# A change to a kernel

A Trainium2 kernel in raw Bass. Each change is traced through the code before it is run; then its result is given, and at the end why.

## The inputs

From the reference program:

~~~python
D_MODEL = 1024
BATCH = 1
SEQ = 256
DEPTH = 2
N_HEADS = 16
HEAD_DIM = D_MODEL // N_HEADS
N_KV_GROUPS = 4
HEADS_PER_GROUP = N_HEADS // N_KV_GROUPS
N_BRANCH = 3
CMP_LEN = 32
CMP_STRIDE = 16
CMP_HIDDEN = 4 * HEAD_DIM
SLC_LEN = 64
SLC_TOP_N = 16
WINDOW = 512
Q_BLOCK = 64
D_FF = 2816
CONV_WIDTH = 3
RMS_EPS = 1e-6
NEG_INF = -1e30
FORCE_SCORE = 1e30
CHUNK = 64
D_RWKV = D_MODEL // 2
RWKV_HEAD = 64
RWKV_HEADS = D_RWKV // RWKV_HEAD
LORA_W = 64
LORA_A = 64
LORA_V = 32
LORA_G = 160
RWKV_GN_EPS = 64e-5
D_MLSTM = D_MODEL // 2
MLSTM_HEADS = 4
MLSTM_HEAD = D_MLSTM // MLSTM_HEADS
CONV_W = 4
MLSTM_NORM_EPS = 1e-5
D_FF_2 = ((8 * D_MODEL // 3 + 255) // 256) * 256
NORM_EPS = 1e-6
HALF = 0.5
RW_SPLITS = (D_RWKV, D_RWKV, D_RWKV, LORA_W, LORA_A, LORA_G)
ML_SPLITS = (D_MLSTM, D_MLSTM, D_MLSTM, D_MLSTM, MLSTM_HEADS, MLSTM_HEADS)
N_RW_IN = 3 * D_RWKV + LORA_W + LORA_A + LORA_G
N_ML_IN = 4 * D_MLSTM + 2 * MLSTM_HEADS
N_GATE = 2 * D_MODEL
def setup_inputs(seed=0):
    out = dict(first_inputs(seed))
    for name, value in second_inputs(seed + 1).items():
        if name != "x":
            out[name + "_2"] = value
    return out
def setup_inputs(seed=0):
    import zlib
    import numpy as np
    out = dict(_drawn_inputs(seed))
    spreads = {}
    factors = {'kv_ada_b': 7.822,
     'rw_w_up_2': 3.368,
     'rw_a0_2': 4.443,
     'rw_k_k_2': 2.786,
     'rw_gn_w_2': 4.45,
     'rw_gn_b_2': 8.0,
     'vres_bias_2': 64.0,
     'ml_conv_b_2': 8.0,
     'ml_i_bias_2': 64.0,
     'ml_norm_w_2': 4.163,
     'ffn2_norm_2': 2.909,
     'vres_down_2': 8.0,
     'vres_up_2': 8.0}
    for name, (base, spread) in spreads.items():
        noise = np.random.default_rng([zlib.crc32(name.encode()), seed]).standard_normal(out[name].shape)
        drawn = base * np.exp(spread * noise) if base else spread * noise
        out[name] = jnp.asarray(drawn.astype(out[name].dtype))
    for name, factor in factors.items():
        out[name] = (out[name] * factor).astype(out[name].dtype)
    return out
~~~

## The kernel

This version passes the check below. Parts that the changes do not touch are left out, as marked.

~~~python
from contextlib import ExitStack
import numpy as np
import concourse.bass as bass
from concourse import mybir
P = 128
TOK = 256
D = 1024
KC = D // P
TILE_COLS = 256
TILE = KC * TILE_COLS
RING = 3
SLOTS = 3
# ... lines 13 to 17 left out
NH, NG, DH = 16, 4, 64
N_CMP, CMP_LEN, CMP_STRIDE = 15, 32, 16
MOD_COLS = 72 + 72 + 16
ADA_TILES = MOD_COLS * P // TILE_COLS
CH = 64
# ... lines 23 to 25 left out
RH, MH = 8, 4
LEVELS = 6
# ... lines 28 to 37 left out
    at, out = 0, {}
# ... lines 39 to 64 left out
    def __init__(self, kind, at, mod=None, gain=None, source=None, rhs=None, layer=None, riders=()):
        self.kind, self.mod, self.gain, self.source, self.rhs, self.layer = kind, mod, gain, source, rhs, layer
        self.riders = list(riders)
        self.tile, self.half, self.front = at["tile"], at["half"], at["front"]
        self.norm, self.pre, self.turn, self.sums = at["norm"], at["pre"], at["turn"], at["sums"]
# ... lines 70 to 80 left out
        self.pe, self.vec, self.act, self.pool = (steps(f"{mixer}_{e}") for e in ("pe", "vec", "act", "pool"))
# ... lines 82 to 87 left out
    at = dict(tile=0, half=0, turn=0, sums=0, front=0, norm=0, pre=0, post=0, update=0, ffn=0, branch=0, scaled=0)
# ... lines 89 to 95 left out
        st.tiles, n = [], at["tile"]
# ... lines 97 to 159 left out
    def step(self, name):
        assert self.names[self.made] == name, (name, self.names[self.made])
        self.made += 1
        return self.sem, 1
    def at(self, name):
        return self.sem, self.value[name]
# ... lines 166 to 179 left out
def attention_steps():
    pe = ["scores0", "scores1", "turned0_0", "values0", "turned1_0", "cmp_scores"]
    vec = ["biased0_0", "biased0_1", "biased1_0", "biased1_1", "q3", "cmp_added", "cmp_scaled", "cmp_min", "cmp_centred",
           "cmp_masked", "cmp_sum", "cmp_floor", "gates", "cmp_gate", "cmp_inv", "pc", "pt1_1"]
    act = ["exp0_0", "exp0_1", "pt0_0", "exp1_0", "exp1_1", "pt1_0", "cmp_exp"]
    for s in range(1, 17):
# ... lines 186 to 190 left out
        act += [f"pt{s}_0"] * (1 < s < 16) + [f"hi{s - 1}"] + [f"exp{s + 1}_{r}" for r in range(2)] * (s < 15)
    return dict(attention_tensor=pe, attention_vector=vec, attention_scalar=act)
def mlstm_steps():
    pe = ["g_turned", "M_spread", "em_spread"] + [f"scores{i}" for i in range(8)] + [f"sums{hd}" for hd in range(MH)]
    vec = ["mu_rest", "li", "xf", "minus_abs", "lf", "F", "g_row", "M_row", "F_plus_M"]
    for p in range(4):
        vec += [f"tap{i}_{j}" for i in (2, 1) for j in (2 * p, 2 * p + 1)] + ["g_col"] * (p == 0)
    vec += [f"gap{i}" for i in range(8)] + [f"{n}{i}" for i in range(8) for n in ("sw", "masked")]
# ... lines 199 to 202 left out
def rwkv_steps(l):
    pe = ["w", "a", "g"] + ["vg"] * l + ["kk_norm", "rk_sum"]
    act = ["lora_w", "lora_tail", "lora_g", "sig_w", "a", "g_taken0", "g_taken1"] + ["vg"] * l + [
        "E_prev", "kk_sq", "kk_ln0", "kk_ln1", "kk_rstd0", "kk_rstd1", "E_inv", "E"]
    vec = ["lora_zero", "one_minus_ka", "lora_tail", "L", "L_prev", "ka", "kk_raw0", "kk_raw1", "kk_raw2", "kk_raw3", "k_mixed",
# ... lines 208 to 234 stand in the diff
    vec += ["gn_centred0", "gn_centred1"] + [f"{n}{j}" for n in ("gn", "with_bonus", "y_a") for j in range(4)] + ["ya_lo"]
    return {f"rwkv{l}_pe": pe, f"rwkv{l}_act": act, f"rwkv{l}_vec": vec, f"rwkv{l}_pool": ["S0"]}
# ... lines 237 to 240 left out
def build(nc, consts_d, vecs_d, c_d, x_d, last_d, cmp_d, lora_d, weights_d, row_d, out_d):
    with ExitStack() as ctx:
        def sb(name, cols, dtype=F32):
            return ctx.enter_context(nc.sbuf_tensor(name, [P, cols], dtype))
        def sem(name):
            return ctx.enter_context(nc.semaphore(name))
# ... lines 247 to 251 left out
        act_t, silu_t = sb("act_t", 2 * TOK), sb("silu_t", 2 * TOK)
        act_hi, act_lo = sb("act_hi", 2 * TOK, F32R), sb("act_lo", 2 * TOK, F32R)
# ... lines 254 to 260 stand in the diff
            a, n = CONST[name]
            return consts[:, a:a + n]
# ... lines 263 to 265 left out
        def tiles(t, n=KC, w=TOK):
# ... lines 267 to 271 left out
        def carve(start, *dims):
            n = int(np.prod(dims))
            assert start + n <= 23296, (start, n)
            v = work[:, start:start + n]
            if len(dims) == 2:
                v = v.rearrange("p (a b) -> p a b", a=dims[0])
            if len(dims) == 3:
                v = v.rearrange("p (a b c) -> p a b c", a=dims[0], b=dims[1])
            if len(dims) == 4:
                v = v.rearrange("p (a b c d) -> p a b c d", a=dims[0], b=dims[1], c=dims[2])
            return v
# ... lines 283 to 286 left out
        def quad(b):
            return bank[b][:, :].rearrange("p (a t) -> p a t", a=4)
# ... lines 289 to 310 left out
        root_ready, turned = sem("root_ready"), sem("turned")
# ... lines 312 to 334 left out
        blocks = carve(8192, 2, 16, NG * N_CMP)
# ... lines 336 to 355 left out
        y_a = carve(C0 + 3072, 4, TOK)
        lora = carve(C0 + 4096, 4, 512)
        kap, rho = carve(C0 + 4096, 4, TOK), carve(C0 + 5120, 4, TOK)
        khat, bhat = carve(C0 + 6144, 4, TOK), carve(C0 + 7168, 4, TOK)
        kap_rho = carve(C0 + 4096, 2, 4, TOK)
        u_b = carve(C0 + 8192, 8, TOK)
        C1 = C0 + 10240
# ... lines 363 to 366 left out
        y_hi = sb("y_hi", 4 * TOK, F32R)[:, :].rearrange("p (j t) -> p j t", j=4)
        y_lo = [t[:, :].rearrange("p (j t) -> p j t", j=2) for t in (act_hi, act_lo)]
# ... lines 369 to 383 stand in the diff
        block = ctx.enter_context(nc.Block())
# ... lines 385 to 406 left out
        def _(pe):
# ... lines 408 to 413 left out
            def mm(out, lhsT, rhs, start, stop, skip=False):
                return nc.tensor.matmul(out, lhsT, rhs, start=start, stop=stop, skip_group_check=skip)
# ... lines 416 to 425 left out
            def turn(st):
# ... lines 427 to 433 left out
                for o in range(2):
                    for t in range(2):
                        pe.wait_ge(x_scaled[t], 2 * st.turn + o + 1)
                        for j in range(4 * o, 4 * o + 4):
                            ins = nc.tensor.transpose(chunk(st, j)[:, t * P:(t + 1) * P],
                                                      xs[:, 2 * t + o, j % 4 * P:(j % 4 + 1) * P], K("ident"))
                            if t == 1:
                                ins.then_inc(turned, 1)
# ... lines 442 to 479 left out
                nc.tensor.transpose(bank[SPARE][0:8, 0:P], post_gain[:, 8 * i:8 * i + 8], K("ident")
                                    ).then_inc(row_turned, 1)
# ... lines 482 to 568 left out
            def nsa(st):
                def scores(s):
# ... lines 571 to 578 left out
                    for br in range(2):
                        for r in range(2):
                            rows_ = slice(r * DH, (r + 1) * DH)
# ... lines 582 to 680 left out
                            ins = nc.tensor.transpose(quad(1)[0:120, i, :], pc[:, at:at + 120], K("ident"))
# ... lines 682 to 727 left out
            def mix(st):
# ... lines 729 to 732 left out
                        ins = nc.tensor.transpose(bank[7][:, c * P:(c + 1) * P], rows[:, 0, c * P:(c + 1) * P], K("ident"))
# ... lines 734 to 755 left out
                def m_sums(p):
# ... lines 757 to 760 left out
                    for hd in (2 * p, 2 * p + 1):
                        pe.wait_ge(*M.vec.at(f"masked{2 * hd + 1}"))
# ... lines 763 to 866 left out
                rows_of = [slice(0, CH), slice(CH, P)]
# ... lines 868 to 1000 stand in the diff
                lin_half(st, 1, 1)
                pe.wait_ge(*R.act.at("gn_squares"))
                for j in range(4):
                    ins = mm(half(2 + j // 2, j % 2), K("blk"), e2[:, j, :], True, True)
# ... lines 1005 to 1034 left out
        def _(act):
            def fn(out, in_, f, bias=0.0, scale=1.0, **kw):
                return nc.scalar.activation(out, in_, f, bias=bias, scale=scale, **kw)
            at_half = [0, 0]
            def hi(q, turn=0):
# ... lines 1040 to 1043 left out
                fn(w_hi[q % SLOTS][:, :], ring[n % RING][:, c * HALF:(c + 1) * HALF], ACT.Copy).then_inc(hi_ready, 1)
# ... lines 1045 to 1057 left out
            def square(st, p, src):
                if p >= 2:
                    act.wait_ge(squares_ready, 4 * st.norm + p - 1)
                fn(piece(sq, 2 + p % 2), src, ACT.Square, accum_out=ss[:, p:p + 1]).then_inc(squares_ready, 1)
            def root(st, t):
                act.wait_ge(inv_ready, 2 * st.norm + t + 1)
                fn(rs[:, t:t + 1], ms[:, t:t + 1], ACT.Sqrt, scale=float(D)).then_inc(root_ready, 1)
# ... lines 1065 to 1071 left out
            def norm(st):
# ... lines 1073 to 1079 left out
                for t in range(2):
# ... lines 1081 to 1083 left out
                    fn(xs[:, t, :], piece(x, t), ACT.Identity, scale=rs[:, 0:1]).then_inc(x_scaled[0], 1)
# ... lines 1085 to 1089 left out
            def parts_of_h(st):
# ... lines 1091 to 1095 left out
                for j in range(KC):
                    if st.kind == "norm":
                        act.wait_ge(turned, chunk_turned(st, j))
                    full = whole(st)
                    if st.mod is None:
                        scale, bias = V(st.gain, j), 0.0
                    else:
                        scale, bias = pre_gain[:, 8 * q + j:8 * q + j + 1], mods[:, sh + j:sh + j + 1]
                    if j in full:
                        fn(y3[:, j, :], chunk(st, j), ACT.Identity, scale=scale, bias=bias).then_inc(h_full, 1)
# ... lines 1106 to 1222 left out
            def mix(st):
# ... lines 1224 to 1294 left out
                fn(small[:, 0:1], m_o[:, 1, 0:1], ACT.Copy).then_inc(*M.act.step("sig_o0"))
# ... lines 1296 to 1298 left out
                fn(small[:, 0:1], m_o[:, 3, 0:1], ACT.Copy).then_inc(*M.act.step("sig_o1"))
# ... lines 1300 to 1317 left out
                for i in range(2):
                    fn(g_up[:, 2 * i:2 * i + 2, :], pair(6 + i), ACT.Copy).then_inc(*R.act.step(f"g_taken{i}"))
# ... lines 1320 to 1330 left out
                fn(bc_e[:, :, :], bc_e[:, :, :], ACT.Exp, scale=-1.0).then_inc(*M.act.step("inv"))
                go(27)
                act.wait_ge(*R.vec.at("L_prev"))
                fn(e6[:, :, :], e6[:, :, :], ACT.Exp, scale=-EXP_MINUS_HALF).then_inc(*R.act.step("E_prev"))
# ... lines 1335 to 1358 left out
                for i in range(2):
                    act.wait_ge(*M.act.at(f"var_ln{i}"))
                    fn(sw[:, 2 * i:2 * i + 2, :], sw[:, 2 * i:2 * i + 2, :], ACT.Exp, scale=-0.5
# ... lines 1362 to 1366 left out
                fn(e7[:, :, :], e5[:, :, :], ACT.Exp, scale=EXP_MINUS_HALF).then_inc(*R.act.step("E_inv"))
                act.wait_ge(*R.pe.at("rk_sum"))
                fn(e8[:, :, :], e5[:, :, :], ACT.Exp, scale=-EXP_MINUS_HALF).then_inc(*R.act.step("E"))
# ... lines 1370 to 1372 left out
                fn(y_hi[:, :, :], y_b[:, :, :], ACT.Copy).then_inc(*M.act.step("yb_hi"))
                go(38)
                take(17, u_b[:, 2:4, :], ACT.Sigmoid)
                go(40)
                take(18, u_b[:, 4:6, :], ACT.Sigmoid)
# ... lines 1378 to 1421 stand in the diff
                take(0)
                advance(st.half + 5)
                act.wait_ge(*R.pe.at("gn_var"))
                for i in range(2):
                    fn(e3[:, 2 * i:2 * i + 2, :], pair(2 + i), ACT.Ln, bias=GN_EPS, scale=1.0 / CH
                       ).then_inc(*R.act.step(f"gn_ln{i}"))
                for i in range(2):
                    act.wait_ge(*R.act.at(f"gn_ln{i}"))
                    fn(e3[:, 2 * i:2 * i + 2, :], e3[:, 2 * i:2 * i + 2, :], ACT.Exp, scale=-0.5
# ... lines 1431 to 1436 left out
                fn(y_hi[:, :, :], y_a[:, :, :], ACT.Copy).then_inc(*R.act.step("ya_hi"))
# ... lines 1438 to 1444 left out
            for st in PLAN:
# ... lines 1446 to 1457 left out
                elif st.kind == "lin4":
# ... lines 1459 to 1461 left out
                    else:
                        act.wait_ge(half_used, st.half - 4)
                        for j in range(KC):
                            act.wait_ge(u_ready, 4 * st.branch - 4 + j // 2 + 1)
                            fn(hi3[:, j, :], u[:, j, :], ACT.Copy).then_inc(h_hi_ready, 1)
# ... lines 1467 to 1481 left out
        def _(pool):
# ... lines 1483 to 1492 left out
            for st in PLAN:
# ... lines 1494 to 1510 left out
                elif st.kind == "mix":
# ... lines 1512 to 1516 left out
                    nc.gpsimd.memset(S[:, :, :], 0.0).then_inc(*R.pool.step("S0"))
        @block.vector
        def _(dve):
            tt, ts_, stt = nc.vector.tensor_tensor, nc.vector.tensor_scalar, nc.vector.scalar_tensor_tensor
            cp = nc.vector.tensor_copy
# ... lines 1522 to 1754 left out
            def kv(st):
                for t in range(4):
# ... lines 1757 to 1759 left out
                    for gi in range(2):
                        g = 2 * (t % 2) + gi
                        for r in range(2):
                            rows_ = slice(r * DH, (r + 1) * DH)
                            src = half(FRONT[f % 2], gi).rearrange("p (m b r) -> p r b m", b=8, r=2)
# ... lines 1765 to 1780 left out
                for br in range(2):
# ... lines 1782 to 1784 left out
                    for c in range(2):
                        src = half(FRONT[f % 2], c).rearrange("p (g d) -> p g d", g=NG)
# ... lines 1787 to 1793 left out
            def compressed():
                dve.wait_ge(*kv_pool.at("zero_cmp"))
                dve.wait_ge(*kv_pe.at("compressed"))
                for r in range(2):
                    rows_ = slice(r * DH, (r + 1) * DH)
# ... lines 1799 to 1805 left out
            def nsa(st):
# ... lines 1807 to 1856 left out
                both, heads_ = (P, 2, NH, N_CMP), (P, 2 * NH, N_CMP)
# ... lines 1858 to 1907 left out
            def mix(st):
# ... lines 1909 to 2015 left out
                cp(lora_in[32:64, 3, :], zp[32:64, 14, :]).then_inc(*Rv.step("lora_tail"))
# ... lines 2017 to 2029 left out
                tt(e6[:, :, :], e5[:, :, :], e1[:, :, :], ALU.subtract).then_inc(*Rv.step("L_prev"))
# ... lines 2031 to 2053 left out
                tt(zk, zk, e8[:, :, :], ALU.mult).then_inc(*Rv.step("k_mixed"))
# ... lines 2055 to 2064 left out
                tt(e8[:, :, :], zr, zk, ALU.mult).then_inc(*Rv.step("rk"))
                go(31)
                dve.wait_ge(*Rv.at("rk"))
                for j in range(4):
                    ts_(e8[:, j, :], e8[:, j, :], V(f"rk{l}", j), None, ALU.mult).then_inc(*Rv.step(f"rk{j}"))
# ... lines 2070 to 2088 left out
                if l == 0:
                    cp(vf, zv).then_inc(*Rv.step("v_mixed"))
                else:
                    dve.wait_ge(*R.act.at("vg"))
                    tt(e1[:, :, :], vf, zv, ALU.subtract).then_inc(*Rv.step("v_gap"))
# ... lines 2094 to 2107 left out
                for i in range(2):
                    o = slice(2 * i, 2 * i + 2)
                    ins = tt(y_lo[i], y_b[:, o, :], y_hi[:, o, :].bitcast(F32), ALU.subtract)
# ... lines 2111 to 2115 left out
                    tt(bonus[:, 2 * i:2 * i + 2, :], pair(2 + i), zp[:, 8 + 2 * i:10 + 2 * i, :], ALU.mult
                       ).then_inc(*Rv.step(f"bonus{i}"))
# ... lines 2118 to 2125 stand in the diff
                go(41)
                dve.wait_ge(*Rv.at("b"))
                dve.wait_ge(*Rv.at("kap"))
                tt(bhat[:, :, :], e4[:, :, :], e7[:, :, :], ALU.mult).then_inc(*Rv.step("bhat"))
                for i in range(4):
# ... lines 2131 to 2133 left out
                    dve.wait_ge(front_taken, f)
                    d = u_b[:, 2 * i:2 * i + 2, :]
# ... lines 2136 to 2151 stand in the diff
                    d = flat(X_t, T)
                    dve.wait_ge(*Rv.at(f"AB1_{T}"))
                    tt(d, flat(AB, T)[:, :, 0:CH], level(0), ALU.mult).then_inc(*Rv.step(f"Xt_off_{T}"))
                    dve.wait_ge(*Rv.at(f"Xt_off_{T}"))
                    tt(d, idn, d, ALU.subtract).then_inc(*Rv.step(f"X_t0_{T}"))
                go(46)
# ... lines 2158 to 2192 stand in the diff
                dve.wait_ge(*R.pe.at("gn_mean"))
                for i in range(2):
                    d = y_a[:, 2 * i:2 * i + 2, :]
                    stt(out=d, in0=pair(i), scalar=-1.0 / CH, in1=d, op0=ALU.mult, op1=ALU.add
# ... lines 2197 to 2199 left out
                for j in range(4):
                    stt(out=y_a[:, j, :], in0=y_a[:, j, :], scalar=V(f"gnw{l}", j), in1=e3[:, j, :], op0=ALU.mult,
                        op1=ALU.mult).then_inc(*Rv.step(f"gn{j}"))
                advance(st.half + 6)
                for j in range(4):
                    dve.wait_ge(*Rv.at(f"gn{j}"))
                    stt(out=y_a[:, j, :], in0=y_a[:, j, :], scalar=V(f"gnb{l}", j), in1=bonus[:, j, :], op0=ALU.add,
                        op1=ALU.add).then_inc(*Rv.step(f"with_bonus{j}"))
                advance(st.half + 7)
                for j in range(4):
                    dve.wait_ge(*Rv.at(f"with_bonus{j}"))
                    tt(y_a[:, j, :], y_a[:, j, :], g_up[:, j, :], ALU.mult).then_inc(*Rv.step(f"y_a{j}"))
# ... lines 2212 to 2230 left out
            for st in PLAN:
# ... lines 2232 to 2259 left out
                elif st.kind == "lin4":
                    src = conv_y if st.rhs == "conv_y" else u
# ... lines 2262 to 2281 left out
    for lv in range(LEVELS):
# ... lines 2283 to 2429 left out
~~~

## The check

Each version is built for the chip and then run in the instruction-level simulator with its race detector on. The run must end, and the outputs must be finite and agree with the reference within bounds. A version can fail by a data race, a semaphore race, a deadlock, NaN or inf, wrong values, a read of memory that it has not written, or a refusal by the build. The simulator fills memory that was never written with NaN and refuses most reads of bytes that still belong to an earlier tile.

## Change 1, to the kernel above

~~~diff
--- before.py
+++ after.py
@@ -208,27 +208,31 @@
            "rk", "rk0", "rk1", "rk2", "rk3", "kk_floor0", "kk_floor1", "kk"] + ["v_gap", "v_gated"] * l + [
         "v_mixed", "b", "kap", "bonus0", "bonus1", "rho", "P", "khat", "bhat"]
     halves = range(2)
-    pe += [f"AB{r}_{T}" for T in halves for r in halves] + [f"turned{i}_0" for i in range(4)] + ["X0t_0", "X0t_1"]
-    act += [f"tok{i}_0" for i in range(4)] + ["X0_0", "X0_1"]
+    pe += [f"AB{r}_{T}" for T in halves for r in halves] + [f"turned{i}_0" for i in range(3)]
+    pe += ["X0t_0", "turned3_0", "X0t_1"]
+    act += [f"tok{i}_0" for i in range(3)] + ["X0_0", "tok3_0", "X0_1"]
     for T in halves:
         vec += [f"AB0_{T}", f"AB1_{T}", f"Xt_off_{T}", f"X_t0_{T}"]
-    extra_pe = {1: (["KK0_0", "KK1_0"], ["turned0_1", "turned1_1"]), 2: (["turned2_1", "turned3_1"], ["KK0_1", "KK1_1"]),
-                3: (["AV_0"], ["AV_1"])}
-    extra_act = {1: ([], ["tok0_1", "tok1_1"]), 2: (["tok2_1", "tok3_1"], []), 3: (["AV_0"], ["AV_1"])}
+    extra_pe = {1: (["KK0_0", "KK1_0"], ["turned0_1"]), 2: (["turned1_1"], ["turned2_1"]),
+                3: (["KK0_1", "KK1_1"], ["turned3_1"]), 4: (["AV_0"], ["AV_1"])}
+    extra_act = {1: ([], ["tok0_1"]), 2: (["tok1_1"], ["tok2_1"]), 3: ([], ["tok3_1"]), 4: (["AV_0"], ["AV_1"])}
     for lv in range(1, LEVELS):
         first, last = extra_pe.get(lv, ([], []))
         pe += [f"U{lv}_{T}" for T in halves] + first + [f"D{lv}_{T}" for T in halves]
         pe += [f"Tr{lv}_{T}" for T in halves] * (lv < LEVELS - 1) + last
         first, last = extra_act.get(lv, ([], []))
         act += first + [f"Xt{lv}_{T}" for T in halves] * (lv < LEVELS - 1) + last
-        vec += [f"U{lv}_{T}" for T in halves] + ["KK0_1", "KK1_1"] * (lv == 3)
-        vec += [f"X{lv}_{T}" if lv < LEVELS - 1 else f"X_t{lv}_{T}" for T in halves] + ["KK0_0", "KK1_0"] * (lv == 1)
-    for T in halves:
-        pe += [f"W_{T}", f"XK_{T}"]
-        act += [f"W_{T}", f"XK_{T}"]
+        vec += [f"U{lv}_{T}" for T in halves]
+        vec += [f"X{lv}_{T}" if lv < LEVELS - 1 else f"X_t{lv}_{T}" for T in halves]
+        vec += [f"KK{e}_{lv // 2}" for e in halves] * (lv in (1, 3))
+    for name in ("W", "XK"):
+        pe += [f"{name}_{T}" for T in halves]
+        act += [f"{name}_{T}" for T in halves]
     for c in range(4):
         pe += [f"SA{c}", f"dS{c}"] + [f"y{c // 2}"] * (c % 2)
-        vec += [f"san{c}", f"S_sum{c}", f"S{c + 1}"] + ["y0"] * (c == 2) + ["y1"] * (c == 3)
+        vec += [f"san{c}", f"S_sum{c}", f"S{c + 1}"]
+    vec += ["y1"]
+    act += ["y0"]
     pe += ["gn_mean", "gn_var"]
     act += ["gn_squares", "gn_ln0", "gn_ln1", "gn_rstd0", "gn_rstd1"]
     act += ["ya_hi"]
@@ -254,7 +258,8 @@
         mods, pre_gain, post_gain = sb("mods", MOD_COLS), sb("pre_gain", 56), sb("post_gain", 48)
         v_first = sb("v_first", 4 * TOK)
         work = sb("work", 23296)
-        bank = [ctx.enter_context(nc.psum_tensor(f"bank{i}", [P, 512], F32)) for i in range(8)]
+        banks = ctx.enter_context(nc.psum_tensor("bank", [P, 8 * 512], F32))
+        bank = [banks[:, i * 512:(i + 1) * 512] for i in range(8)]
         FRONT, SPARE = (4, 5), 6
         cond = v_first
         def K(name):
@@ -369,15 +374,21 @@
         e1, e2, e3, e4, e5, e6, e7, e8 = (carve(C1 + 1024 * i, 4, TOK) for i in range(8))
         lora_in = carve(C1 + 8192, 4, TOK)
         def by_chunk(t):
-            return t.rearrange("p (c j t) -> p c j t", c=4, j=4)
-        AB, KK = carve(C1, 4, 4, 2 * CH), carve(C1 + 2048, 4, 4, 2 * CH)
+            return t.rearrange("p (T e i h t) -> p T e i h t", T=2, e=2, i=2, h=2)
+        def two(b, c, n=TOK):
+            return banks[:, b * 512:(b + 2) * 512].rearrange("p (e c) -> p e c", e=2)[:, :, c:c + n]
+        AB, KK = by_chunk(carve(C1, 2048)), by_chunk(carve(C1 + 2048, 2048))
         X, X_t, U, av, sa_neg = (by_chunk(carve(C1 + 4096 + 1024 * i, 1024)) for i in range(5))
         xkt, wneg = X, U
         tok = [by_chunk(t[:, 1024 * i:1024 * (i + 1)]) for t in (y, sq) for i in range(2)]
-        S = act_t[:, 0:256].rearrange("p (j v) -> p j v", j=4)
+        S = act_t[:, 0:256].rearrange("p (e h v) -> p e h v", e=2, h=2)
         small, mu_rest, row8 = sb("small", 64), sb("mu_rest", 16), sb("row8", P)
         ss, ms, rs, root_of = small[:, 48:52], small[:, 52:54], small[:, 54:56], small[:, 56:57]
         row = sq[:, 0:D]
+        def y_bank(e):
+            return bank[6 + e].rearrange("p (T h t) -> p T h t", T=2, h=2)
+        def pair_rows(t, e):
+            return t.rearrange("p (h e) (T t) -> p e T h t", e=2, T=2)[:, e]
         sgate = carve(C0 + 6144, 8, TOK)
         br_t = carve(C0 + 4096, 2, 2, TOK)
         u = sq3
@@ -868,133 +879,160 @@
                 gst = PLAN[PLAN.index(st) + 1]
                 def tk(c):
                     return slice(c * CH, (c + 1) * CH)
-                def blocks(T):
-                    return [(ci, j, r) for ci in range(2) for j in range(4) for r in range(2)]
-                def at(b, ci, j, r):
-                    return bank[b][rows_of[r], (4 * ci + j) * CH:(4 * ci + j + 1) * CH]
+                def blocks():
+                    return [(ci, h, e, r) for ci in range(2) for h in range(2) for e in range(2) for r in range(2)]
+                def own(r, e):
+                    return rows_of[r]
+                def other(r, e):
+                    return rows_of[r ^ e]
                 def pairs(name, b, left, T):
-                    for ci, j, r in blocks(T):
-                        c = 2 * T + ci
-                        ins = mm(bank[b + ci][rows_of[r], j * P:(j + 1) * P], left[rows_of[r], j, tk(c)],
-                                 kap_rho[rows_of[r], :, j, tk(c)], True, True)
-                        if (j, r) == (3, 1):
-                            ins.then_inc(*R.pe.step(f"{name}{ci}_{T}"))
-                def turned_tokens(i, T, b):
+                    for ci, h, e, r in blocks():
+                        j, c = 2 * h + e, 2 * T + ci
+                        ins = mm(bank[b + e][other(r, e), (2 * ci + h) * P:(2 * ci + h + 1) * P],
+                                 left[rows_of[r], j, tk(c)], kap_rho[rows_of[r], :, j, tk(c)], True, True)
+                        if (ci, h, r) == (1, 1, 1):
+                            ins.then_inc(*R.pe.step(f"{name}{e}_{T}"))
+                def at(b, at_col, ci, h, e, rows_):
+                    return bank[b + e][rows_, at_col + (2 * ci + h) * CH:at_col + (2 * ci + h + 1) * CH]
+                def turned_tokens(i, T, b, at_col):
                     src = (khat, bhat, zp[:, 8:12, :], kap)[i]
-                    for ci, j, r in blocks(T):
-                        ins = mm(at(b, ci, j, r), src[rows_of[r], j, tk(2 * T + ci)], K("ident")[rows_of[r], rows_of[r]],
-                                 True, True)
+                    to = own if i == 3 else other
+                    for ci, h, e, r in blocks():
+                        ins = mm(at(b, at_col, ci, h, e, to(r, e)), src[rows_of[r], 2 * h + e, tk(2 * T + ci)],
+                                 K("ident")[rows_of[r], rows_of[r]], True, True)
                     ins.then_inc(*R.pe.step(f"turned{i}_{T}"))
-                def product(name, b, left, right, T):
-                    for ci, j, r in blocks(T):
-                        c = 2 * T + ci
-                        ins = mm(at(b, ci, j, r), left[rows_of[r], c, j, 0:CH], right[rows_of[r], c, j, 0:CH], True, True)
+                def product(name, b, at_col, left, right, T, source, to):
+                    for ci, h, e, r in blocks():
+                        i = source(r, e)
+                        ins = mm(at(b, at_col, ci, h, e, to(r, e)), left[i, T, e, ci, h, 0:CH],
+                                 right[i, T, e, ci, h, 0:CH], True, True)
                     ins.then_inc(*R.pe.step(f"{name}_{T}"))
-                def turned_blocks(name, b, src, T):
-                    for ci, j, r in blocks(T):
-                        ins = mm(at(b, ci, j, r), src[rows_of[r], 2 * T + ci, j, :], K("ident")[rows_of[r], rows_of[r]],
-                                 True, True)
+                def turned_blocks(name, b, at_col, src, T, to):
+                    for ci, h, e, r in blocks():
+                        i = other(r, e)
+                        ins = mm(at(b, at_col, ci, h, e, to(r, e)), src[i, T, e, ci, h, :], K("ident")[i, i], True, True)
                     ins.then_inc(*R.pe.step(f"{name}_{T}"))
+                def y_at(T, ci, h, e, r):
+                    n = T * TOK + h * P + ci * CH
+                    return bank[6 + e][rows_of[r], n:n + CH]
                 def y_v(T):
-                    for ci, j, r in blocks(T):
-                        c = 2 * T + ci
-                        mm(bank[6 + T][rows_of[r], j * P + ci * CH:j * P + (ci + 1) * CH], tok[2][rows_of[r], c, j, :],
-                           KK[rows_of[r], c, j, CH:2 * CH], ci == 0 and j == 0, False, True)
+                    for ci, h, e, r in blocks():
+                        i = other(r, e)
+                        mm(y_at(T, ci, h, e, r), tok[2][i, T, e, ci, h, :], KK[i, T, e, ci, h, CH:2 * CH],
+                           T == 0 and ci == 0 and h == 0, False, True)
                 fills = [0]
                 def fill():
                     i = fills[0]
                     fills[0] += 1
                     if i == 0:
-                        pe.wait_ge(*R.act.at("W_1"))
+                        pe.wait_ge(*R.act.at("XK_0"))
                     lin_half(gst, i // 6, i // 3 % 2, ks=FILL_KS[i % 3])
                 pe.wait_ge(*R.vec.at("bhat"))
                 pe.wait_ge(*R.vec.at("bonus1"))
                 pairs("AB", 0, bhat, 0)
                 pairs("AB", 2, bhat, 1)
                 pe.wait_ge(front_taken, st.front + 24)
-                for i in range(4):
-                    turned_tokens(i, 0, 4 + i)
-                for T in range(2):
-                    pe.wait_ge(*R.vec.at(f"X_t0_{T}"))
-                    turned_blocks("X0t", 1 + 2 * T, X_t, T)
+                turned_tokens(0, 0, 4, 0)
+                turned_tokens(1, 0, 6, 0)
+                pe.wait_ge(*R.act.at("tok0_0"))
+                turned_tokens(2, 0, 4, TOK)
+                pe.wait_ge(*R.vec.at("X_t0_0"))
+                turned_blocks("X0t", 0, 0, X_t, 0, other)
+                pe.wait_ge(*R.act.at("tok1_0"))
+                turned_tokens(3, 0, 6, TOK)
+                pe.wait_ge(*R.vec.at("X_t0_1"))
+                turned_blocks("X0t", 2, 0, X_t, 1, other)
                 for lv in range(1, LEVELS):
                     for T in range(2):
                         pe.wait_ge(*(R.act.at(f"X0_{T}") if lv == 1 else R.vec.at(f"X{lv - 1}_{T}")))
-                        product(f"U{lv}", 2 * T, AB, X, T)
+                        if lv > 1:
+                            pe.wait_ge(*R.act.at(f"Xt{lv - 1}_{T}"))
+                        product(f"U{lv}", 2 * T, 0, AB, X, T, other, other if lv == 1 else own)
                     if lv == 1:
-                        pe.wait_ge(*R.act.at("tok1_0"))
+                        pe.wait_ge(*R.act.at("tok2_0"))
                         pairs("KK", 4, khat, 0)
                     if lv == 2:
-                        pe.wait_ge(*R.vec.at("KK1_0"))
-                        turned_tokens(2, 1, 4)
-                        turned_tokens(3, 1, 5)
+                        pe.wait_ge(*R.act.at("tok0_1"))
+                        turned_tokens(1, 1, 6, TOK)
                     if lv == 3:
-                        pe.wait_ge(*R.act.at("tok2_1"))
-                        product("AV", 4, KK, tok[2], 0)
+                        pe.wait_ge(*R.act.at("tok1_1"))
+                        pairs("KK", 6, khat, 1)
                     if lv == 4:
-                        y_v(0)
+                        pe.wait_ge(*R.act.at("tok3_1"))
+                        product("AV", 4, 0, KK, tok[2], 0, other, own)
+                    if lv == 5:
+                        y_v(1)
                     for T in range(2):
                         pe.wait_ge(*R.vec.at(f"U{lv}_{T}"))
-                        if lv > 1:
-                            pe.wait_ge(*R.act.at(f"Xt{lv - 1}_{T}"))
-                        if lv < LEVELS - 1:
-                            product(f"D{lv}", 1 + 2 * T, X_t, U, T)
+                        if lv == 1:
+                            product("D1", 2 * T, TOK, X_t, U, T, other, other)
+                        elif lv < LEVELS - 1:
+                            product(f"D{lv}", 2 * T, TOK, X_t, U, T, own, other)
                         else:
-                            product(f"D{lv}", 1 + 2 * T, U, X_t, T)
+                            product(f"D{lv}", 2 * T, TOK, U, X_t, T, own, own)
                     if lv < LEVELS - 1:
                         for T in range(2):
                             pe.wait_ge(*R.vec.at(f"X{lv}_{T}"))
-                            turned_blocks(f"Tr{lv}", 1 + 2 * T, X, T)
+                            turned_blocks(f"Tr{lv}", 2 * T, 0, X, T, own)
                     if lv == 1:
                         pe.wait_ge(*R.act.at("tok3_0"))
-                        turned_tokens(0, 1, 6)
-                        turned_tokens(1, 1, 7)
+                        turned_tokens(0, 1, 6, 0)
                     if lv == 2:
-                        pe.wait_ge(*R.act.at("tok1_1"))
-                        pairs("KK", 6, khat, 1)
+                        pe.wait_ge(*R.vec.at("KK1_0"))
+                        turned_tokens(2, 1, 4, 0)
                     if lv == 3:
-                        pe.wait_ge(*R.act.at("tok3_1"))
+                        pe.wait_ge(*R.act.at("tok2_1"))
+                        turned_tokens(3, 1, 4, TOK)
+                    if lv == 4:
+                        pe.wait_ge(*R.act.at("AV_0"))
                         pe.wait_ge(*R.vec.at("KK1_1"))
-                        product("AV", 5, KK, tok[2], 1)
-                    if lv == 4:
-                        y_v(1)
+                        product("AV", 4, TOK, KK, tok[2], 1, other, own)
+                        y_v(0)
                 for T in range(2):
                     pe.wait_ge(*R.vec.at(f"X_t{LEVELS - 1}_{T}"))
                     pe.wait_ge(*R.act.at(f"AV_{T}"))
-                    product("W", 4 + T, X_t, av, T)
-                    product("XK", 2 * T, tok[3], X_t, T)
-                pair_of = [(j, r) for j in range(4) for r in range(2)]
+                    product("W", 2 * T, 0, X_t, av, T, own, other)
+                product("XK", 4, 0, tok[3], X_t, 0, own, own)
+                pe.wait_ge(*R.act.at("W_0"))
+                product("XK", 0, TOK, tok[3], X_t, 1, own, own)
+                pair_of = [(h, e, r) for h in range(2) for e in range(2) for r in range(2)]
                 for c in range(4):
                     T, cl = c // 2, c % 2
                     pe.wait_ge(*(R.vec.at(f"S{c}") if c else R.pool.at("S0")))
                     if cl == 0:
                         pe.wait_ge(*R.act.at(f"XK_{T}"))
-                    for j, r in pair_of:
-                        ins = mm(at(0, 0, j, r), xkt[rows_of[r], c, j, :], S[rows_of[r], j, :], True, True)
+                    for h, e, r in pair_of:
+                        ins = mm(at(2, 0, 0, h, e, other(r, e)), xkt[rows_of[r], T, e, cl, h, :], S[rows_of[r], e, h, :],
+                                 True, True)
                     ins.then_inc(*R.pe.step(f"SA{c}"))
-                    for j, r in pair_of:
-                        mm(bank[6 + T][rows_of[r], j * P + cl * CH:j * P + (cl + 1) * CH], S[rows_of[r], j, :],
-                           rho[rows_of[r], j, tk(c)], False, False, True)
-                    for j, r in pair_of:
-                        mm(at(1 + 2 * cl, 0, j, r), tok[0][rows_of[r], c, j, :], tok[2][rows_of[r], c, j, :],
-                           j == 0, False, True)
+                    for h, e, r in pair_of:
+                        mm(y_at(T, cl, h, e, r), S[rows_of[r], e, h, :], rho[rows_of[r], 2 * h + e, tk(c)],
+                           False, False, True)
+                    if c == 0:
+                        pe.wait_ge(*R.act.at("XK_1"))
+                    for h, e, r in pair_of:
+                        i = other(r, e)
+                        mm(at(0, 0, 0, h, e, rows_of[r]), tok[0][i, T, e, cl, h, :], tok[2][i, T, e, cl, h, :],
+                           h == 0, False, True)
                     fill()
                     pe.wait_ge(*R.vec.at(f"san{c}"))
-                    for j, r in pair_of:
-                        ins = mm(at(1 + 2 * cl, 0, j, r), tok[1][rows_of[r], c, j, :], sa_neg[rows_of[r], c, j, :],
-                                 False, j == 3, True)
+                    for h, e, r in pair_of:
+                        i = other(r, e)
+                        ins = mm(at(0, 0, 0, h, e, rows_of[r]), tok[1][i, T, e, cl, h, :], sa_neg[i, T, e, cl, h, :],
+                                 False, h == 1, True)
                     ins.then_inc(*R.pe.step(f"dS{c}"))
                     if cl == 0:
                         fill()
                         continue
-                    for ci, j, r in blocks(T):
-                        ins = mm(bank[6 + T][rows_of[r], j * P + ci * CH:j * P + (ci + 1) * CH],
-                                 sa_neg[rows_of[r], 2 * T + ci, j, :], AB[rows_of[r], 2 * T + ci, j, CH:2 * CH],
-                                 False, ci == 1 and j == 3, True)
+                    for ci, h, e, r in blocks():
+                        i = other(r, e)
+                        ins = mm(y_at(T, ci, h, e, r), sa_neg[i, T, e, ci, h, :], AB[i, T, e, ci, h, CH:2 * CH],
+                                 False, T == 1 and ci == 1 and h == 1, True)
                     ins.then_inc(*R.pe.step(f"y{T}"))
             def gates(st, R):
                 lin_half(st, 1, 0)
                 pe.wait_ge(*R.vec.at("y1"))
+                pe.wait_ge(*R.act.at("y0"))
                 for j in range(4):
                     ins = mm(half(j // 2, j % 2), K("blk"), y_a[:, j, :], True, True)
                 ins.then_inc(*R.pe.step("gn_mean"))
@@ -1378,44 +1416,53 @@
                 go(42)
                 take(19, u_b[:, 6:8, :], ACT.Sigmoid)
                 go(46)
-                def tokens(i, T, b):
+                def tokens(i, T, b, at_col):
                     act.wait_ge(*R.pe.at(f"turned{i}_{T}"))
-                    fn(flat(tok[i], T), bank[b][:, :], ACT.Copy).then_inc(*R.act.step(f"tok{i}_{T}"))
-                def flat(t, T):
-                    return t[:, 2 * T:2 * T + 2].rearrange("p c j t -> p (c j t)")
+                    fn(by_bank(tok[i], T), two(b, at_col), ACT.Copy).then_inc(*R.act.step(f"tok{i}_{T}"))
+                def by_bank(t, T):
+                    return t[:, T].rearrange("p e i h t -> p e (i h t)")
                 def a_v(T):
                     act.wait_ge(*R.pe.at(f"AV_{T}"))
-                    fn(flat(av, T), bank[4 + T][:, :], ACT.Copy).then_inc(*R.act.step(f"AV_{T}"))
-                for i in range(4):
-                    tokens(i, 0, 4 + i)
-                for T in range(2):
+                    fn(by_bank(av, T), two(4, T * TOK), ACT.Copy).then_inc(*R.act.step(f"AV_{T}"))
+                def first_x(T):
                     act.wait_ge(*R.pe.at(f"X0t_{T}"))
-                    fn(flat(X, T), bank[1 + 2 * T][:, :], ACT.Copy).then_inc(*R.act.step(f"X0_{T}"))
+                    fn(by_bank(X, T), two(2 * T, 0), ACT.Copy).then_inc(*R.act.step(f"X0_{T}"))
+                tokens(0, 0, 4, 0)
+                tokens(1, 0, 6, 0)
+                tokens(2, 0, 4, TOK)
+                first_x(0)
+                tokens(3, 0, 6, TOK)
+                first_x(1)
                 for lv in range(1, LEVELS - 1):
                     if lv == 2:
-                        tokens(2, 1, 4)
-                        tokens(3, 1, 5)
-                    if lv == 3:
+                        tokens(1, 1, 6, TOK)
+                    if lv == 4:
                         a_v(0)
                     for T in range(2):
                         act.wait_ge(*R.pe.at(f"Tr{lv}_{T}"))
-                        fn(flat(X_t, T), bank[1 + 2 * T][:, :], ACT.Copy).then_inc(*R.act.step(f"Xt{lv}_{T}"))
+                        fn(by_bank(X_t, T), two(2 * T, 0), ACT.Copy).then_inc(*R.act.step(f"Xt{lv}_{T}"))
                     if lv == 1:
-                        tokens(0, 1, 6)
-                        tokens(1, 1, 7)
+                        tokens(0, 1, 6, 0)
+                    if lv == 2:
+                        tokens(2, 1, 4, 0)
                     if lv == 3:
+                        tokens(3, 1, 4, TOK)
+                    if lv == 4:
                         a_v(1)
                 for T in range(2):
                     act.wait_ge(*R.pe.at(f"W_{T}"))
-                    fn(flat(wneg, T), bank[4 + T][:, :], ACT.Copy, scale=-1.0).then_inc(*R.act.step(f"W_{T}"))
+                    fn(by_bank(wneg, T), two(2 * T, 0), ACT.Copy, scale=-1.0).then_inc(*R.act.step(f"W_{T}"))
+                for T, b, at_col in ((0, 4, 0), (1, 0, TOK)):
                     act.wait_ge(*R.pe.at(f"XK_{T}"))
-                    fn(flat(xkt, T), bank[2 * T][:, :], ACT.Copy).then_inc(*R.act.step(f"XK_{T}"))
+                    fn(by_bank(xkt, T), two(b, at_col), ACT.Copy).then_inc(*R.act.step(f"XK_{T}"))
             def gates(st, R):
                 def take(t):
                     f = st.front + t
                     act.wait_ge(half_used, st.half + 2 * t + 2)
                     fn(sgate[:, 2 * t:2 * t + 2, :], pair(FRONT[f % 2]), ACT.Sigmoid).then_inc(front_taken, 1)
                 advance(st.half + 3)
+                act.wait_ge(*R.pe.at("y1"))
+                fn(pair_rows(y_a, 0), y_bank(0), ACT.Copy).then_inc(*R.act.step("y0"))
                 act.wait_ge(*R.vec.at("gn_centred1"))
                 fn(e2[:, :, :], y_a[:, :, :], ACT.Square).then_inc(*R.act.step("gn_squares"))
                 advance(st.half + 4)
@@ -2118,8 +2165,9 @@
                 go(39)
                 dve.wait_ge(*R.act.at("E"))
                 tt(rho[:, :, :], zr, e8[:, :, :], ALU.mult).then_inc(*Rv.step("rho"))
-                pcol = small[:, 20:36].rearrange("p (j c) -> p j c", j=4)
-                cp(pcol, e8.rearrange("p j (c t) -> p j c t", t=CH)[:, :, :, CH - 1]).then_inc(*Rv.step("P"))
+                pcol = small[:, 20:36].rearrange("p (e h c) -> p e h c", e=2, h=2)
+                cp(pcol, e8.rearrange("p (h e) (c t) -> p e h c t", e=2, t=CH)[:, :, :, :, CH - 1]
+                   ).then_inc(*Rv.step("P"))
                 go(40)
                 dve.wait_ge(*R.act.at("E_inv"))
                 tt(khat[:, :, :], zk, e7[:, :, :], ALU.mult).then_inc(*Rv.step("khat"))
@@ -2136,16 +2184,21 @@
                     tt(d, d, pair(FRONT[f % 2]), ALU.mult).then_inc(front_taken, 1)
                 def level(i):
                     return K(f"level{i}").unsqueeze(1).to_broadcast([P, RH, CH])
-                def heads(b):
-                    return bank[b][:, :].rearrange("p (m t) -> p m t", m=RH)
+                def level_2(i):
+                    return K(f"level{i}").unsqueeze(1).unsqueeze(1).to_broadcast([P, 2, 4, CH])
+                def heads(b, at_col):
+                    return two(b, at_col).rearrange("p e (m t) -> p e m t", m=4)
+                def by_bank(t, T):
+                    return t[:, T].rearrange("p e i h t -> p e (i h) t")
                 def flat(t, T):
-                    return t[:, 2 * T:2 * T + 2].rearrange("p c j t -> p (c j) t")
+                    return t[:, T].rearrange("p e i h t -> p (e i h) t")
                 idn = K("ident64").unsqueeze(1).to_broadcast([P, RH, CH])
                 at_mask = CONST["strict"][0]
                 both = consts[:, at_mask:at_mask + 2 * CH].unsqueeze(1).to_broadcast([P, 4, 2 * CH])
-                def masked(name, ci, T, dst, b):
-                    dve.wait_ge(*R.pe.at(f"{name}{ci}_{T}"))
-                    tt(dst[:, 2 * T + ci], quad(b + ci), both, ALU.mult).then_inc(*Rv.step(f"{name}{ci}_{T}"))
+                def masked(name, e, T, dst, b):
+                    dve.wait_ge(*R.pe.at(f"{name}{e}_{T}"))
+                    tt(dst[:, T, e].rearrange("p i h t -> p (i h) t"), quad(b + e), both, ALU.mult
+                       ).then_inc(*Rv.step(f"{name}{e}_{T}"))
                 for T in range(2):
                     masked("AB", 0, T, AB, 2 * T)
                     masked("AB", 1, T, AB, 2 * T)
@@ -2158,35 +2211,33 @@
                 for lv in range(1, LEVELS):
                     for T in range(2):
                         dve.wait_ge(*R.pe.at(f"U{lv}_{T}"))
-                        tt(flat(U, T), heads(2 * T), level(lv), ALU.mult).then_inc(*Rv.step(f"U{lv}_{T}"))
-                    if lv == 3:
-                        masked("KK", 0, 1, KK, 6)
-                        masked("KK", 1, 1, KK, 6)
+                        tt(by_bank(U, T), heads(2 * T, 0), level_2(lv), ALU.mult).then_inc(*Rv.step(f"U{lv}_{T}"))
                     for T in range(2):
                         dve.wait_ge(*R.pe.at(f"D{lv}_{T}"))
                         dst, nm = (X, "X") if lv < LEVELS - 1 else (X_t, "X_t")
-                        tt(flat(dst, T), flat(dst, T), heads(1 + 2 * T), ALU.subtract).then_inc(*Rv.step(f"{nm}{lv}_{T}"))
-                    if lv == 1:
-                        masked("KK", 0, 0, KK, 4)
-                        masked("KK", 1, 0, KK, 4)
+                        tt(by_bank(dst, T), by_bank(dst, T), heads(2 * T, TOK), ALU.subtract
+                           ).then_inc(*Rv.step(f"{nm}{lv}_{T}"))
+                    if lv in (1, 3):
+                        masked("KK", 0, lv // 2, KK, 4 + lv // 2 * 2)
+                        masked("KK", 1, lv // 2, KK, 4 + lv // 2 * 2)
+                def one_chunk(t, c):
+                    return t[:, c // 2, :, c % 2].rearrange("p e h t -> p e (h t)")
+                state, factor = S.rearrange("p e h v -> p e (h v)"), pcol.rearrange("p e h c -> p (e h) c")
                 for c in range(4):
-                    T, cl = c // 2, c % 2
-                    if cl == 0:
-                        dve.wait_ge(*R.act.at(f"W_{T}"))
+                    if c % 2 == 0:
+                        dve.wait_ge(*R.act.at(f"W_{c // 2}"))
                     dve.wait_ge(*R.pe.at(f"SA{c}"))
-                    stt(out=sa_neg[:, c], in0=bank[0][:, 0:256].rearrange("p (j v) -> p j v", j=4), scalar=-1.0,
-                        in1=wneg[:, c], op0=ALU.mult, op1=ALU.add).then_inc(*Rv.step(f"san{c}"))
+                    stt(out=one_chunk(sa_neg, c), in0=two(2, 0, P), scalar=-1.0, in1=one_chunk(wneg, c),
+                        op0=ALU.mult, op1=ALU.add).then_inc(*Rv.step(f"san{c}"))
                     dve.wait_ge(*R.pe.at(f"dS{c}"))
-                    tt(S, S, bank[1 + 2 * cl][:, 0:256].rearrange("p (j v) -> p j v", j=4), ALU.add
-                       ).then_inc(*Rv.step(f"S_sum{c}"))
+                    tt(state, state, two(0, 0, P), ALU.add).then_inc(*Rv.step(f"S_sum{c}"))
                     dve.wait_ge(*Rv.at(f"S_sum{c}"))
-                    tt(S, S, pcol[:, :, c].unsqueeze(2).to_broadcast([P, 4, CH]), ALU.mult).then_inc(*Rv.step(f"S{c + 1}"))
-                    if c == 2:
-                        dve.wait_ge(*R.pe.at("y0"))
-                        cp(y_a[:, :, 0:P], quad(6)).then_inc(*Rv.step("y0"))
+                    s_all = S.rearrange("p e h v -> p (e h) v")
+                    tt(s_all, s_all, factor[:, :, c].unsqueeze(2).to_broadcast([P, 4, CH]), ALU.mult
+                       ).then_inc(*Rv.step(f"S{c + 1}"))
                     dve.wait_ge(*Rv.at(f"S{c + 1}"))
                 dve.wait_ge(*R.pe.at("y1"))
-                cp(y_a[:, :, P:2 * P], quad(7)).then_inc(*Rv.step("y1"))
+                cp(pair_rows(y_a, 1), y_bank(1)).then_inc(*Rv.step("y1"))
             def gates(st, R):
                 l, Rv = st.layer, R.vec
                 advance(st.half + 3)
~~~

### Trace

1. The diff in order.
   - Step lists: token turns, KK, AV, W and XK are reordered; `y0` moves from the vector list to the scalar list.
   - PSUM: eight tensors become one `[P, 8*512]` tensor sliced into `bank[i]`. `two(b, c, n)` views two neighbouring banks.
   - Layouts: AB, KK, X, X_t, U, av, sa_neg and tok become (T,e,i,h,t); S becomes (e,h,v). `y_bank` and `pair_rows` are new.
   - PE: head (h,e,r) goes to bank b+e, on rows `r` (own) or `r^e` (other). U, Tr and W use columns 0-255 of banks 2T and 2T+1; D uses 256-511. y lies in banks 6/7 by e.
   - Scalar: copies through `two`, plus `y0` in `gates`.
   - Vector: P layout, masks, level products, state loop and `y1`.

2. Do the step names match issue order, as `assert self.names[self.made] == name` demands?
   - PE issues AB0_0, AB1_0, AB0_1, AB1_1, turned0_0..2_0, X0t_0, turned3_0, X0t_1. Level 1 is U, KK0_0/KK1_0, D, Tr, turned0_1. Level 2 is U, turned1_1, D, Tr, turned2_1. Level 3 is U, KK_1, D, Tr, turned3_1. Level 4 is U, AV_0, D, Tr, AV_1. Level 5 is U, D. Then come W_0, W_1, XK_0, XK_1. The lists say the same.
   - Scalar has tok0, tok1, tok2, X0_0, tok3, X0_1; Xt1, tok0_1; tok1_1, Xt2, tok2_1; Xt3, tok3_1; AV_0, Xt4, AV_1; W, XK; then y0 before gn_squares. That agrees.
   - Vector KK uses `lv // 2` at levels 1 and 3, giving 0 and 1 in both places. It ends with y1.

3. Do the rows agree? Let o = r^e.
   - AB, KK and tok0..2 land on o, tok3 on r. X_t0 is computed from AB, so it is on o. X0t goes o to o, so X is on o. U1 and D1 are all on o.
   - Tr1 is `own`: X_t moves to r. U2 is (other, own), so U is on r. D2 is (own, other): X_t and U are both on r, the output is on o, and X on o is updated. Levels 3 and 4 repeat this.
   - D5 is (own, own): U and X_t are on r, and X_t is updated on r.
   - AV (other, own) puts av on r. W (own, other) puts wneg on o. XK (own, own) reads tok3 and X_t on r.
   - SA reads xkt and S on r and outputs on o, matching wneg and sa_neg. dS reads tok and sa_neg on o and outputs on r, matching S. y reads AB, KK and sa_neg on o and writes r. Every pair of operands shares its rows.

4. Do the indices agree?
   - AB is 2048/16 = 128 wide, and `quad` position 2ci+h equals (i h).
   - Small blocks sit at (2ci+h)*64, and `by_bank` flattens (i h t) to 256. SA and dS sit at h*64, and `two(…, P)` is 128 wide.
   - y columns are T*256+h*128+ci*64, and `y_bank` splits (T h t) with t=128. `pair_rows` splits j into (h e), so j = 2h+e.
   - pcol takes column CH-1 in (e h c) order, and `factor` pairs (e h) with S. These agree.

5. Can an engine read a bank pair while PE writes its other half, now that U and D share banks?
   - T=0, level 1: U1_0 waits X0_0; D1_0 waits the vector `U1_0`; Tr1_0 waits `X1_0`, the reader of D; U2_0 waits `Xt1_0`, the reader of Tr. The added `if lv > 1` wait ahead of U closes this.
   - Level 5: W_T waits `X_t5_T`, after D5_T was read.
   - Banks 4/5: turned2_0 waits tok0_0; KK_0 waits tok2_0; turned2_1 waits KK1_0; turned3_1 waits tok2_1; AV_0 waits tok3_1; AV_1 waits AV_0; XK_0 follows the waits on both AV copies.
   - Banks 6/7: turned3_0 waits tok1_0; turned0_1 waits tok3_0; turned1_1 waits tok0_1; KK_1 waits tok1_1; y_v(0) follows `KK1_1`. Every reader is waited out.

6. Chunk loop.
   - XK_1 in banks 0/1 waits W_0. SA0 in banks 2/3 waits XK_0, and the scalar queue is strict FIFO with W_1 ahead of XK_0, so the read of banks 2/3 is finished. dS0 in banks 0/1 waits `XK_1`.
   - c=1: SA1 waits S1, after san0 and S_sum0 have read both pairs. c=3 repeats this. c=2 waits S2 and XK_1.
   - The first fill waits XK_0, the last printed reader of banks 4/5. `lin_half` itself is left out.

7. Do the written bits survive? The Trainium skill's PSUM page says a starting matmul clears the bits of the whole bank in its quadrants.
   - y_v(0) starts only at ci=0, h=0, once per (e,r), before anything else is in banks 6/7. y_v(1), issued at level 5, has no start and overwrites cleared columns. Later parts accumulate.
   - dS starts at h=0 per (e,r); h=1 overwrites cleared columns, and the tok[1] part adds.
   - Sharing a bank between y0 and y1 would make an early read of y0 collide with writes of y1. The scalar `y0` copy waits `R.pe.at("y1")`, reads bank 6, and the vector copy reads bank 7.

8. Can different row tiles collide? The same page says writes from different row tiles into one bank and quadrant must not coincide.
   - Within one product each quadrant of a bank has one source row group. Across products the mapping changes in odd banks, for example AB to X0t, D1 to Tr1, U5 to D5, XK_1 to dS. Each change has a wait on a reader of the earlier output.
   - Bank 7 is looser: S·rho is r to r, while the sa_neg·AB part is o to r. At c=1 the wait on `san1` depends on SA1, issued before rho, so it does not cover rho. Between them stand the dS matmuls and `fill()`, whose contraction shape is not printed.
   - y0 to rho at c=2 has the wait on S2, which covers dS1 and not y0, then eight SA matmuls. The skill says matmuls start and complete in program order, so PSUM data land in issue order and values hold. A physical overlap would require rho or y writes to remain in flight across these intervening matmuls; the printed code shows no adjacent pair. This is the open remainder.

9. SBUF reuse.
   - Xt_lv is written after Tr_lv, itself after D_lv read X_t. U_lv is written after the PE step U_lv, issued after D_{lv-1}. wneg over U follows D5_T, and xkt over X follows U5_T.
   - X_t at D5 was loaded by Xt4, which U5 waited for.
   - y_a: gn_mean waits both `y1` and `y0`, and the vector centring waits gn_mean, so the removed vector copy's ordering is replaced.

10. Is there a cycle? Scalar tok3_0 waits turned3_0, which waits tok1_0, earlier on its queue. Scalar AV_0 at level 4 waits PE AV_0, which waits tok3_1 from level 3. AV_1 waits AV_0 and KK1_1, which the vector engine does after X3. y0 in `gates` waits y1, finished in `mix`. None of these closes a loop.

11. Operand legality: the widest new views have three free dimensions (`level_2`, `heads`, `pair_rows`). Each vector product takes one PSUM input, and every PSUM source is fp32. Matmul outputs stay within one bank. `S[:, :, :]` names fewer indices than dimensions, as `t[:, T]` does. No refusal is evident.

12. Nothing certain was found. The riskiest new access is the shared y bank, closed for readers by `act.wait_ge(*R.pe.at("y1"))`; the mixed row tiles in bank 7 carry the remaining doubt. The forecast is that the version passes.

Verdict before the run: it passes the check (chance of passing: 75 in 100).

### Result

The version failed with a data race.

~~~text
PsumBankConflict: PSUM bank conflict (core 0): PE WRITE(bank) and the earlier PE WRITE(bank) both use PSUM bank 7, partitions 0-31, and nothing orders them: the earlier instruction is PE instruction #10829 and engine PE is only synchronized with PE instructions through #10822. PSUM collision: two Tensor Engine matmuls from different row tiles (stationary operands at SBUF partitions 0 and 64, tiling mode 64x64) write the same PSUM bank quadrant (partitions 0-63 and 0-63) without ordering. The PE array runs different row tiles of one tiling mode concurrently; on trn2 this is NRT error 1004 (PSUM_COLLISION) at 4 or more fp32 columns per matmul and silently wrong sums at 1-2 columns.
Prior Instruction I-10993 :  PE Matmult out=[dt.float32@bank_set+3776:[[4096, 64], [1, 64]]] in=[dt.float32@work_set+9792:[[23296, 64], [1, 64]], dt.float32@act_t_set+192:[[512, 64], [1, 64]]] start_tensor_calc=False stop_tensor_calc=False tile_size=(64, 64) tile_position=(0, 0) 
Current Instruction I-11021 :  PE Matmult out=[dt.float32@bank_set+3584:[[4096, 64], [1, 64]]] in=[dt.float32@work_set+1505600:[[23296, 64], [1, 64]], dt.float32@work_set+1513472:[[23296, 64], [1, 64]]] start_tensor_calc=False stop_tensor_calc=False tile_size=(64, 64) tile_position=(64, 0) 
~~~

## Trying a fix

Step 8 found it: at c=1 rho's write at 3776 (h=1, e=1, r=0, row tile 0) meets the first `sa_neg` write at 3584 (row tile 64); `san1` reaches #10822, not #10829. A repair must order rho before y0 and y1, and y0 before rho at c=2.

~~~diff
--- before.py
+++ after.py
@@ -1006,7 +1006,4 @@
                                  True, True)
                     ins.then_inc(*R.pe.step(f"SA{c}"))
-                    for h, e, r in pair_of:
-                        mm(y_at(T, cl, h, e, r), S[rows_of[r], e, h, :], rho[rows_of[r], 2 * h + e, tk(c)],
-                           False, False, True)
                     if c == 0:
                         pe.wait_ge(*R.act.at("XK_1"))
@@ -1018,4 +1015,7 @@
                     pe.wait_ge(*R.vec.at(f"san{c}"))
                     for h, e, r in pair_of:
+                        mm(y_at(T, cl, h, e, r), S[rows_of[r], e, h, :], rho[rows_of[r], 2 * h + e, tk(c)],
+                           False, False, True)
+                    for h, e, r in pair_of:
                         i = other(r, e)
                         ins = mm(at(0, 0, 0, h, e, rows_of[r]), tok[1][i, T, e, cl, h, :], sa_neg[i, T, e, cl, h, :],
@@ -1025,4 +1025,5 @@
                         fill()
                         continue
+                    pe.wait_ge(*R.vec.at(f"S_sum{c}"))
                     for ci, h, e, r in blocks():
                         i = other(r, e)
~~~

`S_sum{c}` waits `dS{c}`, issued after rho, so it orders rho before the `sa_neg` part at c=1 and c=3. With rho moved behind `san2`, which waits SA2, y0 is finished before rho at c=2. Rho still precedes `dS{c}`, so S is not overwritten early. No step name or count changes, and no wait closes a loop. The remaining risk is a later fault in `gates` or in unprinted code that this one hid. Chance of passing: 86 in 100.

The patched version passed the check.

The run confirms that the order now given satisfies the check; the patched version was not run on a chip. It cures the fault with more order than needed: y0 and y1 also wait for dS and the vector sum `S_sum{c}`, and rho gives up its place ahead of the `san{c}` wait. Moving rho behind `san2` for c=2 is not proven by itself, since no run tested either hunk alone. No further place shows in the printed lines.

## Why change 1 failed

The deciding rule is in the message and on the Trainium skill's PSUM page: different row tiles may not write one bank and quadrant at the same time, and software must keep them apart. Different columns of the bank do not help. Before the change all three y products read and wrote `rows_of[r]`, so each quadrant had one row tile, and y0 and y1 had separate banks.

At 64 fp32 columns a collision gives error 1004. The hazard is real on a chip, but whether these two matmuls overlap in time, with dS and fill matmuls between them, was not run.

The trace in hindsight. Step 8 went wrong in its conclusion, not in its facts: it had the pair and saw that neither `san1` nor S2 covers the earlier group.

It then let program order and the intervening matmuls stand in for a wait. The PSUM page it cited leaves the synchronising to software. In-order start and completion does not stop two tiles from being in flight together, so "no adjacent pair" was no ordering to the detector.

A test for a wait that rests on a PE step issued at or after rho1 would have failed on the printed lines. The same test fails for rho2 after y0, likely a further report, not run; in the patched version `san2`, which follows SA2, stands between them.

To carry over. When a relayout makes an output quadrant of one PSUM bank take operands from a different row half, list every pair of matmul groups there with different row tiles of one tiling mode, and require a wait on the earlier group's own completion or on a later PE step, or an explicit drain. Queue order and intervening matmuls do not count.
